# A change to a kernel

A Trainium2 kernel in raw Bass. Each change is traced through the code before it is run; then its result is given, and at the end why.

## The inputs

From the reference program:

~~~python
D_MODEL = 2048
BATCH = 1
SEQ = 256
DEPTH = 1
F32 = jnp.float32
CHUNK = 64
N_META = 16
N_MIXERS = 3
CONV_WIDTH = 31
MLA_HEADS = D_MODEL // 128
MLA_Q_LORA = D_MODEL // 4
MLA_KV_LORA = D_MODEL // 8
MLA_NOPE = 128
MLA_ROPE = 64
MLA_V = 128
ROPE_THETA = 10000.0
Q_BLOCK = 128
HGRN_HEAD_DIM = 128
HGRN_HEADS = D_MODEL // HGRN_HEAD_DIM
HGRN_BLOCK = 16
N_EXPERTS = 32
N_GROUPS = 4
EXPERTS_PER_GROUP = N_EXPERTS // N_GROUPS
TOP_K = 2
EXPERT_FF = D_MODEL // 4
MOE_BLOCK = 256
DEEPNORM_ALPHA = (2 * DEPTH) ** 0.25
DEEPNORM_BETA = (8 * DEPTH) ** -0.25
N_CONV_LAYERS = len(range(0, DEPTH, N_MIXERS))
N_MLA_LAYERS = len(range(1, DEPTH, N_MIXERS))
N_HGRN_LAYERS = len(range(2, DEPTH, N_MIXERS))
LN_EPS = 1e-5
RMS_EPS = 1e-6
kernel_name = 'hybrid_chunk_causal_conv_mla_hgrn2_moe'
~~~

The reference program's inputs, by name, type and shape:

~~~text
x: float32 [1, 256, 2048]
meta_tokens: float32 [16, 2048]
ln_mix_g: float32 [1, 2048]
ln_mix_b: float32 [1, 2048]
ln_ffn_g: float32 [1, 2048]
ln_ffn_b: float32 [1, 2048]
conv_pw1_w: float32 [1, 2048, 4096]
conv_pw1_b: float32 [1, 4096]
conv_dw_w: float32 [1, 31, 2048]
conv_dw_b: float32 [1, 2048]
conv_ln_g: float32 [1, 2048]
conv_ln_b: float32 [1, 2048]
conv_pw2_w: float32 [1, 2048, 2048]
conv_pw2_b: float32 [1, 2048]
mla_wdq: float32 [0, 2048, 512]
mla_q_norm_g: float32 [0, 512]
mla_wuq: float32 [0, 512, 3072]
mla_wdkv: float32 [0, 2048, 320]
mla_kv_norm_g: float32 [0, 256]
mla_wukv: float32 [0, 256, 4096]
mla_wo: float32 [0, 2048, 2048]
hgrn_w_in: float32 [0, 2048, 8192]
hgrn_lb_logits: float32 [1, 2048]
hgrn_norm_g: float32 [0, 128]
hgrn_wo: float32 [0, 2048, 2048]
router_w: float32 [2048, 32]
router_b: float32 [32]
moe_w_gate: float32 [1, 32, 2048, 512]
moe_w_up: float32 [1, 32, 2048, 512]
moe_w_down: float32 [1, 32, 512, 2048]
~~~

## The kernel

This version passes the check below. Parts that the changes do not touch are left out, as marked.

~~~python
import concourse.bass as bass
from concourse import mybir
from concourse.bass import ds
from contextlib import ExitStack
D = 2048
SEQ = 256
META = 16
LEN = META + SEQ
TAPS = 31
E = 32
GROUPS = 4
PER = E // GROUPS
FF = 512
P = 128
KT = D // P
TT = SEQ // P
SLOTS = 64
BLOCKS = SEQ // SLOTS
ALPHA = 2.0 ** 0.25
LN_EPS = 1e-5
PAD = TAPS - 1 - META
PAR = 5 + TAPS
RING = 12
RAW = 4
PARTS = 4
W1_CHUNKS = 2 * KT
W_CHUNKS = W1_CHUNKS + KT
QUAD = 4
QUADS = E // QUAD
# ... lines 30 to 32 left out
BEGUN = 2
SUMMED = 4
# ... lines 35 to 40 stand in the diff
SHIFT_TILES = KT - 2
SHIFTED = ((0, 4), (4, 8), (8, 12), (12, 14))
SQUARED = ((0, 4), (4, 8), (14, 15), (8, 12), (12, 14), (15, 16))
NORMED = ((0, 1), (1, 2), (2, 4), (4, 8), (8, 12), (12, 16))
def build(nc, xT_in, x_in, par_in, w1, w2, b2, ln1_g, ln1_b, ln2_g, ln2_b, rw_in, rb_in, wg, wu, wd, out):
    f32, bf16, u32, i32 = mybir.dt.float32, mybir.dt.bfloat16, mybir.dt.uint32, mybir.dt.int32
    f32r = mybir.dt.float32r
    ALU, ACT, AX = mybir.AluOpType, mybir.ActivationFunctionType, mybir.AxisListType
    ctx = ExitStack()
    with ctx:
        def sb(name, shape, dt=f32):
            return ctx.enter_context(nc.sbuf_tensor(name, shape, dt))
        def sem(name):
            return ctx.enter_context(nc.semaphore(name))
# ... lines 55 to 66 left out
        hT = xT[:, :, 0:SEQ]
        s_lo = under("s_lo", [P, KT, SEQ])
        conv = sb("conv", [P, KT, SEQ])
        x_hi = under("x_hi", [P, KT, LEN])
# ... lines 71 to 78 stand in the diff
        terms_r = under("terms_r", [P, TERMS, SEQ])
        terms = sb("terms", [P, TERMS, SEQ])
# ... lines 81 to 83 left out
        ones = sb("ones", [P, P])
        mean_w = sb("mean_w", [P, P])
        ident = sb("ident", [P, P])
# ... lines 87 to 90 left out
        before = sb("before", [P, P], bf16)
        ones_b = sb("ones_b", [P, P], bf16)
        rw = sb("rw", [P, KT * E])
        logit_parts = glu_sig[:, 0, 0:SEQ]
        norm_tmp = glu_sig[:, 1, 0:TT]
        rb = sb("rb", [P, E])
        stats = sb("stats", [P, TT, 4, 6])
        mv = sb("mv", [P, TT, 2])
        rstd = sb("rstd", [P, TT])
# ... lines 100 to 114 stand in the diff
        picked = sb("picked", [P, E])
        routed = sb("routed", [P, TT, E], bf16)
        rank = sb("rank", [P, TT, E])
        weight = sb("weight", [P, TT, E])
# ... lines 119 to 123 left out
        slot_no = sb("slot_no", [P, BLOCKS, SLOTS])
        pick = sb("pick", [P, TT, QUAD, SLOTS], f32r)
# ... lines 126 to 137 stand in the diff
        wd_end = wd.rearrange("e (f p) n -> e p f n", p=P)
        ps = ctx.enter_context(nc.psum_tensor("ps", [P, 8, 512], f32))
        def running(j):
            bank = 7 - j % 2
# ... lines 142 to 151 stand in the diff
        arrived_odd = sem("arrived_odd")
        first_used = sem("first_used")
        freed = [sem(f"freed{s}") for s in range(RING)]
        xT_in_s = [sem("xT_lo"), sem("xT_hi")]
        par_s, x_s, b2_s, gain_s, bias_s, rw_s, rb_s = (
            sem(n) for n in ("par_in", "x_in", "b2_in", "gain_in", "bias_in", "rw_in", "rb_in"))
# ... lines 158 to 162 left out
        w_used = sem("w_used")
        primed = sem("primed")
# ... lines 165 to 174 left out
        shift_ps, shifted = sem("shift_ps"), sem("shifted")
        centred = sem("centred")
        squared = sem("squared")
        var_in = sem("var_in")
# ... lines 179 to 181 left out
        pool_steps = sem("pool_steps")
        scaled = sem("scaled")
# ... lines 184 to 193 stand in the diff
        logit_sum = sem("logit_sum")
        scores_s = sem("scores")
# ... lines 196 to 199 left out
        weighted = sem("weighted")
# ... lines 201 to 203 left out
        x_sb = sem("x_sb")
# ... lines 205 to 215 left out
        total_0 = sem("total_0")
# ... lines 217 to 220 left out
        def wait(eng, s, value):
            if isinstance(value, int) and value <= 0:
                return
            eng.wait_ge(s, value)
# ... lines 225 to 277 left out
        def _(sp):
# ... lines 279 to 289 left out
            def pw2_chunk(k):
                n = W1_CHUNKS + k
                low_made(sp, n - RAW)
                sp.dma_start(ring[:, raw_slot(n), :], w2[k * P:(k + 1) * P, :]).then_inc(arrived[raw_slot(n)], 16)
# ... lines 294 to 299 stand in the diff
            for part in range(2):
                sp.dma_start(b2_rows[part:part + 1, :].bitcast(f32).rearrange("o (p k) -> o p k", k=KT),
                             b2_parts[:, part, :].bitcast(f32)).then_inc(b2_rows_s, 16)
            for k in range(RAW):
# ... lines 304 to 317 stand in the diff
                        for c in (2 * a, 2 * a + 1):
# ... lines 319 to 325 left out
                    src = w_v[ds(e, 1), a, :, :].rearrange("o p n -> (o p) n")
                    if (kind, a) == ("gate", 0) and in_advance(n):
                        continue
                    if (kind, a) == ("gate", 0) and not n_is_first(n):
                        odd = q % 2
                        sp.wait_ge(first_used, n)
# ... lines 332 to 335 left out
                    if in_halves(n) and kind != "down":
                        for half in range(2):
                            if (a, half) == (0, 1):
                                sp.wait_ge(first_used, n + 1)
# ... lines 340 to 382 left out
        def _(pool):
# ... lines 384 to 429 left out
            def shift_tiles(a, b):
                pool.wait_ge(kept, b)
                pool.wait_ge(shifted, 1)
                part = conv[:, a:b, :]
                nc.gpsimd.tensor_tensor(part, part, shift.rearrange("p (o t) -> p o t", o=1)
                                        .broadcast_to([P, b - a, SEQ]), ALU.subtract).then_inc(centred, 1)
            def inverse_root(count, dst, var):
                pool.wait_ge(var_ready, count)
                nc.gpsimd.tensor_tensor(dst, var, minus_half[:, 0:dst.shape[1]], ALU.pow).then_inc(root_made, 1)
# ... lines 439 to 449 left out
            for n in range(W1_CHUNKS + 2, W_CHUNKS):
# ... lines 451 to 462 stand in the diff
                cols = slice(c * 512, (c + 1) * 512)
                pool.wait_ge(scaled_r, c + 1)
                nc.gpsimd.tensor_tensor(result[:, 1, cols], result[:, 1, cols], bias[:, cols], ALU.add
                                        ).then_inc(out_pool, 1)
        @block.scalar
        def _(act):
            def preload(func):
                act.preload_act_table(func)
            def high(n, c):
                act.wait_ge(arrived[raw_slot(c)], 16 * (n - c) // RAW + 16 * (c // RAW) + 16)
                wait(act, w_used, n - PARTS + 1)
# ... lines 474 to 476 left out
            for half in range(2):
                high(half, half)
                act.wait_ge(xT_in_s[half], 16)
# ... lines 480 to 484 left out
            def gates_of(i):
                for j in range(4):
                    tile = 4 * i + j
                    last = isinstance(tile, int) and tile == KT - 1
                    at = tile * PAR
# ... lines 490 to 535 left out
            for c, (a, b) in enumerate(SQUARED):
# ... lines 537 to 540 left out
                nc.scalar.activation(squares[:, a:b, :], conv[:, a:b, :], ACT.Square).then_inc(squared, 1)
# ... lines 542 to 544 left out
            act.wait_ge(var_in, 1)
            nc.scalar.activation(rstd_c, var_c, ACT.Sqrt).then_inc(root, 1)
            preload(ACT.Silu)
            for k in range(KT):
# ... lines 549 to 551 left out
                nc.scalar.activation(conv[:, k, :], conv[:, k, :], ACT.Silu,
                                     scale=par[:, k * PAR + 3:k * PAR + 4],
# ... lines 554 to 580 stand in the diff
                    chunk_used(act, UP_END, n + 1)
                    wait(act, mid_done, n)
                    nc.scalar.activation(act_sb, ps_gu[:, q % 2 * 256:q % 2 * 256 + 256], ACT.Silu).then_inc(act_done, 1)
                    if q == QUAD - 1 and ends:
                        break
                    if q == QUAD - 1:
                        copy_x(i + 1)
                    chunk_used(act, DOWN_END, n + 1)
                    wait(act, add_ps, 8 * (2 * i + q // 2))
# ... lines 590 to 595 stand in the diff
            late = load_late(act)
# ... lines 597 to 624 left out
        def _(dve):
            n_step, n_root = [0], [0]
            def done(ins):
                n_step[0] += 1
                ins.then_inc(step, 1)
                dve.wait_ge(step, n_step[0])
# ... lines 631 to 662 left out
            def conv_tile(tile):
# ... lines 664 to 680 left out
                nc.vector.tensor_tensor(rest, sums_ab[0], rest, ALU.add).then_inc(taps, 1)
                dve.wait_ge(taps, count + DVE_TAPS + 1)
                if tile == KT - 1:
                    nc.vector.tensor_tensor(conv[:, tile, :], sums_ab[1], rest, ALU.add).then_inc(taps, 1)
                    return
                nc.vector.tensor_tensor(sums_ab[1], sums_ab[1], rest, ALU.add).then_inc(taps, 1)
                dve.wait_ge(taps, count + DVE_TAPS + 2)
                if tile >= SHIFT_TILES:
                    dve.wait_ge(shifted, 1)
                    nc.vector.tensor_tensor(conv[:, tile, :], sums_ab[1], shift, ALU.subtract).then_inc(taps, 1)
                elif tile == 0:
                    nc.vector.tensor_copy(total_c, sums_ab[1]).then_inc(taps, 1)
                else:
                    nc.vector.tensor_tensor(total_c, sums_ab[1], total_c, ALU.add).then_inc(taps, 1)
            make_u(0)
            for tile in range(KT):
                conv_tile(tile)
                if tile == 4:
# ... lines 699 to 704 stand in the diff
                a, b = NORMED[c]
                dve.wait_ge(centred, 4)
                part = conv[:, a:b, :]
                done(nc.vector.tensor_tensor(part, part, over_tiles(mean_sb, a, b), ALU.subtract))
            def scale_tiles(c):
                a, b = NORMED[c]
                part = conv[:, a:b, :]
                nc.vector.tensor_tensor(part, part, over_tiles(rstd_c, a, b), ALU.mult).then_inc(scaled, 1)
            def split_tiles(c):
                a, b = NORMED[c]
                dve.wait_ge(silu_c, b)
                nc.vector.tensor_copy(s_hi[:, a:b, :], conv[:, a:b, :]).then_inc(s_hi_s, 1)
                dve.wait_ge(s_hi_s, c + 1)
                nc.vector.tensor_tensor(s_lo[:, a:b, :], conv[:, a:b, :], s_hi[:, a:b, :].bitcast(f32),
                                        ALU.subtract).then_inc(s_lo_s, 1)
            dve.wait_ge(sums, 1)
            done(nc.vector.tensor_copy(mean_sb, ps_mean))
            done(nc.vector.tensor_tensor(newton, ps_mean, mean_sb, ALU.mult))
# ... lines 723 to 728 stand in the diff
            done(nc.vector.reciprocal(rstd_c, rstd_c))
# ... lines 730 to 733 left out
            for c in range(2, len(NORMED)):
                centre_tiles(c)
# ... lines 736 to 807 stand in the diff
                    sel[:, t, :].rearrange("p (g e) -> p g e", g=GROUPS),
                    gmark[:, t, :].rearrange("p (g o) -> p g o", o=1).broadcast_to([P, GROUPS, PER]), ALU.add)
            done(ins)
# ... lines 811 to 831 stand in the diff
                    pick[:, :, :, :],
                    slot_no[:, ds(block_of(QUAD * i), 1), :].rearrange("p (o i) s -> p o i s", o=1)
# ... lines 834 to 840 stand in the diff
                ins = nc.vector.tensor_scalar(more[:, b:b + 1], most[:, :], float(b * SLOTS), float(QUADS),
                                              ALU.is_gt, ALU.mult)
            done(ins)
            done(nc.vector.reduce_sum(quads_f[:, 0:1], more[:, :], AX.X))
            done(nc.vector.tensor_scalar(quads_f[:, 1:2], quads_f[:, 0:1], -1.0, None, ALU.add))
            done(nc.vector.tensor_scalar(quads_f[:, 2:3], quads_f[:, 0:1], 16.0, -24.0, ALU.mult, ALU.add))
# ... lines 847 to 852 stand in the diff
                                                   scale=1.0, scalar=0.0, op0=ALU.mult, op1=ALU.add,
                                                   accum_out=gates[:, k, t:t + 1]).then_inc(step, 1)
                    n_step[0] += 1
                    dve.wait_ge(step, n_step[0])
            done(nc.vector.tensor_tensor(gsum[:, :], gates[:, 0, :], gates[:, 1, :], ALU.add))
            done(nc.vector.reciprocal(gsum[:, :], gsum[:, :]))
            for k in range(2):
                ins = nc.vector.tensor_tensor(gates[:, k, :], gates[:, k, :], gsum[:, :], ALU.mult)
# ... lines 861 to 866 left out
            def add_rows(adds, banks):
                for k in banks:
                    dve.wait_ge(add_ps, adds + k + 1)
                    part = h[:, k // 4, k % 4 * 512:(k % 4 + 1) * 512]
                    nc.vector.tensor_tensor(part, part, ps_add[:, k % 2, :], ALU.add).then_inc(added, 1)
            def quad(i, ends=False, adds=None):
# ... lines 873 to 875 left out
                wait(dve, pT_ps, 2 * i)
                nc.vector.tensor_tensor(
                    pick_w[:, :, :, :], pick[:, :, :, :].bitcast(f32),
                    weight[:, :, ds(expert_of(QUAD * i), QUAD)].rearrange("p t (i o) -> p t i o", o=1)
                    .broadcast_to([P, TT, QUAD, SLOTS]), ALU.mult).then_inc(weighted, 1)
# ... lines 881 to 890 stand in the diff
                    combines = q % 2 == 0 and not (q == 0 and isinstance(i, int))
                    dve.wait_ge(act_done, n + 1)
                    wait(dve, midT_ps, n)
                    up = 256 - q % 2 * 256
                    nc.vector.tensor_tensor(mid, act_sb, ps_gu[:, up:up + 256], ALU.mult).then_inc(mid_done, 1)
# ... lines 896 to 902 left out
                    if q % 2 == 1:
                        dve.wait_ge(pT_ps, pair + 1)
                        wait(dve, add_ps, 8 * pair)
                        nc.vector.tensor_copy(pickT[:, :, :], ps_pT.rearrange("p (t c) -> p t c", t=TT)
# ... lines 907 to 912 stand in the diff
                                          ps_y[SLOTS:P, :, :].rearrange("p b n -> p (b n)")).then_inc(y_sb[1], 1)
# ... lines 914 to 932 left out
            def end_add(c):
                cols = slice(c * 512, (c + 1) * 512)
# ... lines 935 to 983 left out
        def _(pe):
# ... lines 985 to 1026 left out
            def squares_part(c):
                pe.wait_ge(squared, c + 1)
                for k in range(*SQUARED[c]):
                    mm = nc.tensor.matmul(ps_var, mean_w[:, :], squares[:, k, :], start=(k == 0),
# ... lines 1031 to 1039 left out
            nc.tensor.matmul(ps_shift, mean_w[:, :], total_c, start=True, stop=True).then_inc(shift_ps, 1)
            pe.wait_ge(b2_rows_s, 32)
# ... lines 1042 to 1047 stand in the diff
            for bank in range(2):
                prime_x(bank)
            pe.wait_ge(shifted, 1)
# ... lines 1051 to 1055 left out
            squares_part(5).then_inc(sums, 1)
            prime_x(3)
# ... lines 1058 to 1064 stand in the diff
            mm.then_inc(primed, 1)
            def pw2_part(t, k):
# ... lines 1067 to 1070 left out
                for at, (part, nb) in enumerate(order):
# ... lines 1072 to 1076 left out
                    mm = nc.tensor.matmul(ps[:, 4 * t + nb, :], s_part[:, k, t * P:(t + 1) * P],
                                          ring_r[:, slot, nb * 512:(nb + 1) * 512],
                                          start=False, stop=(k == KT - 1 and part == 2))
                    if k == KT - 1 and part == 2 and at < len(order) - (1 if t == 1 else 0):
                        mm.then_inc(pw2, 1)
                return mm
            for step_k in range(KT + PW2_LEAD):
# ... lines 1084 to 1088 left out
                if step_k >= PW2_LEAD:
                    k = step_k - PW2_LEAD
# ... lines 1091 to 1119 stand in the diff
            nc.tensor.matmul(ps[:, 2, E:2 * E], before[:, :], routed[:, 1, :], start=False, stop=True)
            nc.tensor.matmul(ps[:, 3, 0:E], ones_b[:, :], routed[:, 0, :], start=True, stop=False)
            nc.tensor.matmul(ps[:, 3, 0:E], ones_b[:, :], routed[:, 1, :], start=False, stop=True
                             ).then_inc(ranks_ps, 1)
            def gather(i, banks):
                pe.wait_ge(picked_s, i + 1)
                for b in banks:
                    wait(pe, x_sb, 8 * i + b - 1)
                    for kk in range(2):
                        for at, (part, t) in enumerate(((h_hi, 0), (h_hi, 1), (h_lo, 0), (h_lo, 1))):
                            mm = nc.tensor.matmul(ps_x[:, b % 2, kk * 256:(kk + 1) * 256],
                                                  part[:, t, 2 * b + kk, :],
# ... lines 1132 to 1137 stand in the diff
                pe.wait_ge(y_sb[0], rows)
                pe.wait_ge(y_sb[1], rows)
                pe.wait_ge(pT_sb, pairs)
                for k in banks:
                    t, cb = k // 4, k % 4
                    wait(pe, added, adds + max(k - 1, 0))
# ... lines 1144 to 1149 left out
            def end_down(c, n):
# ... lines 1151 to 1158 left out
                for f in range(4):
                    for g in range(2):
                        mm = nc.tensor.matmul(ps_y[g * SLOTS:(g + 1) * SLOTS, c % 2, 0:256],
# ... lines 1162 to 1173 left out
            def quad(i, ends=False, adds=None):
                if adds is None:
                    adds = 16 * i - 8 if not ends else last_adds
                for q in range(QUAD):
# ... lines 1178 to 1184 left out
                    for m in range(4):
# ... lines 1186 to 1201 left out
                        if q == 0:
                            pe.wait_ge(x_sb, 8 * i + 2 * m + 2)
                        for c in range(4):
                            for hh in range(2):
                                mm = nc.tensor.matmul(
# ... lines 1207 to 1210 left out
                        if m == 1:
                            mm.then_inc(first_used, 1)
# ... lines 1213 to 1219 stand in the diff
                        pe.wait_ge(weighted, i + 1)
                        wait(pe, pT_sb, pair)
                        for t in range(TT):
                            mm = nc.tensor.transpose(ps_pT[:, t * P:(t + 1) * P],
                                                     pick_w[:, t, q - 1:q + 1, :].rearrange("p i s -> p (i s)"),
                                                     ident[:, :])
                        mm.then_inc(pT_ps, 1)
# ... lines 1227 to 1229 left out
                    wait(pe, midT_sb, n)
                    for c in range(2):
                        src = mid[:, c * P:(c + 1) * P] if ends and q == QUAD - 1 else mid[:, c::2]
                        mm = nc.tensor.transpose(ps_mid[:, c * P:(c + 1) * P], src, ident[:, :])
                    mm.then_inc(midT_ps, 1)
# ... lines 1235 to 1247 left out
                    wait(pe, y_sb[0], n)
                    wait(pe, y_sb[1], n)
                    for f in range(4):
                        s = 8 + f
                        landed(8 + f // 2 * 2, n)
                        for nb in range(2):
                            for g in range(2):
                                mm = nc.tensor.matmul(ps_y[g * SLOTS:(g + 1) * SLOTS, nb, :],
                                                      midT[:, f % 2, (f // 2) * SLOTS:(f // 2 + 1) * SLOTS],
                                                      ring[:, s, g * 1024 + nb * 512:g * 1024 + (nb + 1) * 512],
# ... lines 1258 to 1266 stand in the diff
            late = load_late(pe)
            late_adds = load_late_adds(pe)
# ... lines 1269 to 1278 left out
def kernel(**inputs):
# ... lines 1280 to 1289 left out
    rw = inp["router_w"].reshape(KT, P, E).transpose(1, 0, 2).reshape(P, KT * E)
# ... lines 1291 to 1304 left out
~~~

## The check

Each version is built for the chip and then run in the instruction-level simulator with its race detector on. The run must end, and the outputs must be finite and agree with the reference within bounds. A version can fail by a data race, a semaphore race, a deadlock, NaN or inf, wrong values, a read of memory that it has not written, or a refusal by the build. The simulator fills memory that was never written with NaN and refuses most reads of bytes that still belong to an earlier tile.

## Change 1, to the kernel above

~~~diff
--- before.py
+++ after.py
@@ -35,6 +35,7 @@
 DVE_TAPS = TAPS - BEGUN - SUMMED
 AHEAD = 8
 WARM = 22
+AFTER_LOGITS = 12
 TERMS = 17
 PAIR_OF = (0, 1, 2, 1)
 TILE_OPS = DVE_TAPS + 3
@@ -71,8 +72,12 @@
         h = sb("h", [P, TT, D])
         gain_bias_r = under("gain_bias_r", [P, 2, D])
         b2_rows = gain_bias_r[0:2, 1, :]
-        gain_bias = sb("gain_bias", [P, 2, D])
-        gain, bias = gain_bias[:, 0, :], gain_bias[:, 1, :]
+        h_lo_all = sb("h_lo_all", [P, 2, D])
+        gain, bias = (conv[:, 8 * a:8 * a + 8, :].rearrange("p k t -> p (k t)") for a in range(2))
+        gain_cols, bias_cols = sb("gain_cols", [P, KT]), sb("bias_cols", [P, KT])
+        gain_k, bias_k = sb("gain_k", [P, KT]), sb("bias_k", [P, KT])
+        row_sums = sb("row_sums", [P, 2, E])
+        offset = sb("offset", [P, TT, E])
         par = sb("par", [P, KT * PAR])
         glu_sig = sb("glu_sig", [P, 2, LEN])
         u = sb("u", [P, 2, PAD + LEN])
@@ -100,15 +105,11 @@
         score = sb("score", [P, TT, E])
         sel = sb("sel", [P, TT, E])
         top8 = sb("top8", [P, TT, GROUPS, 8])
-        gscore = sb("gscore", [P, TT, GROUPS])
         gbest = sb("gbest", [P, TT])
-        gmark = sb("gmark", [P, TT, GROUPS])
-        gfirst = sb("gfirst", [P, TT])
         grank = sb("grank", [P, GROUPS])
         sel_in = sb("sel_in", [P, TT, E])
         best = sb("best", [P, TT, 8])
         best_at = sb("best_at", [P, TT, 8], u32)
-        best_f = sb("best_f", [P, TT, 2])
         hot = sb("hot", [P, 2, TT, E])
         gates = sb("gates", [P, 2, TT])
         gsum = sb("gsum", [P, TT])
@@ -126,12 +127,13 @@
         pick_w = sb("pick_w", [P, TT, QUAD, SLOTS])
         pickT = sb("pickT", [P, TT, P])
         h_hi = terms_r[:, 0:16, :].rearrange("p (t b) (a n) -> p t (b a) n", t=TT, a=2)
-        h_lo = s_lo[:, :, :].rearrange("p (t b) (a n) -> p t (b a) n", t=TT, a=2)
+        h_lo = gain_bias_r[:, :, :].rearrange("p t (k n) -> p t k n", n=P)
         def by_k(t, g):
             return h[:, t, g * 1024:(g + 1) * 1024].rearrange("p (n c) -> p c n", c=8)
-        xgT = gain_bias[:, :, :].rearrange("p a (k i s) -> p (a k) i s", i=QUAD, s=SLOTS)
+        xgT = conv[:, :, :].rearrange("p k (i s) -> p k i s", i=QUAD)
         y_all = sb("y", [P, D])
         y = y_all[:, :]
+        bias_rw = pick_w[:, :, :, :].rearrange("p t i s -> p (t i s)")
         act_sb, mid = u[:, 0, 0:256], u[:, 1, 0:256]
         midT = par[:, 0:256].rearrange("p (c s) -> p c s", c=2)
         result = ring[:, 0:TT, :]
@@ -142,10 +144,20 @@
             return ps[:, bank, 0:SEQ], ps[:, bank, SEQ:2 * SEQ]
         def products_of(j):
             return terms[:, SUMMED * (j % 2):SUMMED * (j % 2) + SUMMED, :]
+        ps_sums = ps[:, 5, SEQ:SEQ + 2 * E]
+        ps_raw = ps[:, 6, 0:TT * E].rearrange("p (t e) -> p t e", t=TT)
+        ps_score, ps_hot, ps_rank0 = (ps[:, 7, a * TT * E:(a + 1) * TT * E].rearrange("p (t e) -> p t e", t=TT)
+                                      for a in range(3))
+        small = 3 * TT * E
+        gscore, gmark = (ps[:, 7, small + a * TT * GROUPS:small + (a + 1) * TT * GROUPS]
+                         .rearrange("p (t g) -> p t g", t=TT) for a in range(2))
+        gfirst = ps[:, 7, small + 2 * TT * GROUPS:small + 2 * TT * GROUPS + TT]
+        best_f = ps[:, 7, small + 32:small + 32 + 2 * TT].rearrange("p (t k) -> p t k", t=TT)
         ps_shift, ps_mean, ps_var = ps[:, 5, 0:SEQ], ps[:, 5, 0:SEQ], ps[:, 4, 0:SEQ]
         ps_end = ps[:, 4:6, :]
         ps_gain = ps[:, 0:3, :]
         SCALED_BANK = (6, 7, 3, 4)
+        ROWS_BANK = (6, 4)
         ps_gu, ps_mid, ps_pT = ps[:, 0, :], ps[:, 1, 0:256], ps[:, 1, 256:512]
         ps_y, ps_x, ps_add = ps[:, 2:4, :], ps[:, 4:6, :], ps[:, 6:8, :]
         arrived = [sem(f"arrived{s}") for s in range(RING)]
@@ -184,10 +196,14 @@
         silu_c = sem("silu_c")
         pw2 = sem("pw2")
         step = sem("step")
-        h_ready = sem("h_ready")
+        cols_s = sem("cols_in")
+        rows_sum_in, sums_ps, sums_sb = sem("rows_sum_in"), sem("sums_ps"), sem("sums_sb")
+        raw_sb = sem("raw_sb")
+        rows_ps = sem("rows_ps")
+        normed = sem("normed")
         hT_ps = sem("hT_ps")
         hT_sb = sem("hT_sb")
-        h_hi_0, h_lo_0, h_split_1 = sem("h_hi_0"), sem("h_lo_0"), sem("h_split_1")
+        h_hi_s, h_lo_s = sem("h_hi"), sem("h_lo")
         logits_T = sem("logits_T")
         logits = sem("logits")
         logit_sb = sem("logit_sb")
@@ -294,6 +310,14 @@
             xT_v = xT_in.rearrange("(k p) t -> p k t", p=P)
             pw1_chunks(0, xT_v)
             sp.dma_start(b2_cols[:, :], b2.rearrange("o (p k) -> (o p) k", k=KT)).then_inc(b2_s, 16)
+            sp.dma_start(rw[:, :], rw_in).then_inc(rw_s, 16)
+            sp.dma_start(rb[:, :], rb_in.broadcast_to([P, E])).then_inc(rb_s, 16)
+            for dst, src in ((gain_cols, ln1_g), (bias_cols, ln1_b)):
+                sp.dma_start(dst[:, :], src.rearrange("o (k p) -> p (o k)", p=P),
+                             allow_slow_non_contiguous=True).then_inc(cols_s, 16)
+            for dst, src in ((gain_k, ln1_g), (bias_k, ln1_b)):
+                sp.dma_start(dst[:, :].rearrange("p (g c) -> p g c", g=2),
+                             src.rearrange("o (g p c) -> p (o g) c", g=2, c=8)).then_inc(cols_s, 16)
             with sp.Fori(1, KT // 4) as i:
                 pw1_chunks(i)
             sp.wait_ge(b2_lo, 1)
@@ -304,14 +328,8 @@
                 pw2_chunk(k)
             sp.wait_ge(w_used, W1_CHUNKS)
             sp.dma_start(h[:, :, :], x_in.rearrange("(t p) d -> p t d", p=P)).then_inc(x_s, 16)
-            sp.dma_start(gain, ln1_g.broadcast_to([P, D])).then_inc(gain_s, 16)
-            sp.dma_start(rw[:, :], rw_in).then_inc(rw_s, 16)
-            sp.dma_start(rb[:, :], rb_in.broadcast_to([P, E])).then_inc(rb_s, 16)
             for k in range(RAW, KT):
                 pw2_chunk(k)
-                if k == RAW + 3:
-                    sp.wait_ge(primed, 1)
-                    sp.dma_start(bias, ln1_b.broadcast_to([P, D])).then_inc(bias_s, 16)
             def expert_chunks(n, e, q, ends=False):
                 for kind, a, s in LOADS:
                     if ends and kind == "down":
@@ -451,12 +469,13 @@
                 low(n, n % 4)
             for t in range(TT):
                 inverse_root(1 + t, rstd[:, t:t + 1], mv[:, t, 1:2])
-            pool.wait_ge(h_hi_0, 2)
-            pool.wait_ge(w_used, W_CHUNKS)
-            for g in range(2):
+            pool.wait_ge(primed, 1)
+            for n in range(4):
+                t, g = n % 2, n // 2
                 part = slice(8 * g, 8 * g + 8)
-                nc.gpsimd.tensor_tensor(h_lo[:, 0, part, :], by_k(0, g), h_hi[:, 0, part, :].bitcast(f32),
-                                        ALU.subtract).then_inc(h_lo_0, 1)
+                pool.wait_ge(h_hi_s, n + 1)
+                nc.gpsimd.tensor_tensor(h_lo[:, t, part, :], by_k(t, g), h_hi[:, t, part, :].bitcast(f32),
+                                        ALU.subtract).then_inc(h_lo_s, 1)
             inverse_root(1 + TT, rstd[:, :], mv[:, :, 1])
             pool.wait_ge(bias2_s, 16)
             for c in range(4):
@@ -554,27 +573,42 @@
                                      bias=par[:, k * PAR + 4:k * PAR + 5]).then_inc(silu_c, 1)
             for n in range(W1_CHUNKS + PARTS + 1, W_CHUNKS):
                 high(n, n)
+            preload(ACT.Sigmoid)
+            for n in range(4 * TT):
+                if n < 7:
+                    act.wait_ge(pw2, n + 1)
+                else:
+                    act.wait_ge(w_used, W_CHUNKS)
+                nc.scalar.activation(h[:, n // 4, n % 4 * 512:(n % 4 + 1) * 512], ps[:, n, :], ACT.Copy
+                                     ).then_inc(raw_sb, 1)
             for n in range(4):
                 t, half = n // 2, n % 2
-                if n == 2:
-                    for g in range(2):
-                        nc.scalar.activation(h_hi[:, 0, 8 * g:8 * g + 8, :], by_k(0, g), ACT.Copy).then_inc(h_hi_0, 1)
-                    act.wait_ge(logits, 1)
-                    nc.scalar.activation(logit_parts[:, 0:P], ps[:, 0, 0:P], ACT.Copy).then_inc(logit_sb, 1)
                 act.wait_ge(hT_ps, n + 1)
                 nc.scalar.activation(hT[:, 8 * half:8 * half + 8, t * P:(t + 1) * P],
                                      ps[:, 4 * t + 2 * half:4 * t + 2 * half + 2, :]
                                      .rearrange("p b (k c) -> p (b k) c", c=P), ACT.Copy).then_inc(hT_sb, 1)
-            preload(ACT.Sigmoid)
+            act.wait_ge(logits, 1)
+            nc.scalar.activation(logit_parts[:, 0:P], ps[:, 0, 0:P], ACT.Copy).then_inc(logit_sb, 1)
+            def high_rows(n):
+                t, g = n % 2, n // 2
+                act.wait_ge(normed, t + 1)
+                nc.scalar.activation(h_hi[:, t, 8 * g:8 * g + 8, :], by_k(t, g), ACT.Copy).then_inc(h_hi_s, 1)
+            high_rows(0)
             act.wait_ge(logit_sum, 1)
-            nc.scalar.activation(score[:, :, :], score[:, :, :], ACT.Sigmoid).then_inc(scores_s, 1)
+            nc.scalar.activation(ps_score, ps_raw, ACT.Sigmoid).then_inc(scores_s, 1)
+            nc.scalar.activation(score[:, :, :], ps_raw, ACT.Sigmoid).then_inc(scores_s, 1)
+            for n in range(1, 4):
+                high_rows(n)
             preload(ACT.Silu)
             def copy_x(i):
                 chunk_used(act, UP_END, QUAD * i)
                 for b in range(8):
                     act.wait_ge(x_ps, 8 * i + b + 1)
-                    nc.scalar.activation(xgT[:, 2 * b:2 * b + 2, :, :], ps_x[:, b % 2, :].rearrange(
-                        "p (k i s) -> p k i s", k=2, s=SLOTS), ACT.Copy).then_inc(x_sb, 1)
+                    for k in (2 * b, 2 * b + 1):
+                        ins = nc.scalar.activation(xgT[:, k, :, :].rearrange("p i s -> p (i s)"),
+                                                   ps_x[:, b % 2, k % 2 * 256:(k % 2 + 1) * 256], ACT.Identity,
+                                                   scale=gain_k[:, k:k + 1], bias=bias_k[:, k:k + 1])
+                    ins.then_inc(x_sb, 1)
             def quad(i, ends=False):
                 for q in range(QUAD):
                     n = QUAD * i + q
@@ -590,6 +624,7 @@
                     half = slice(q % 2 * SLOTS, (q % 2 + 1) * SLOTS)
                     nc.scalar.activation(y[half, 0:1024], ps_y[0:SLOTS, :, :].rearrange("p b n -> p (b n)"), ACT.Copy
                                          ).then_inc(y_sb[0], 1)
+            act.wait_ge(cols_s, 64)
             copy_x(0)
             quad(0)
             quads = load_quads(act)
@@ -699,6 +734,12 @@
                     dve.wait_ge(b2_hi, 1)
                     nc.vector.tensor_tensor(b2_parts[:, 1, :], b2_cols[:, :], b2_parts[:, 0, :].bitcast(f32),
                                             ALU.subtract).then_inc(b2_lo, 1)
+                    dve.wait_ge(rw_s, 16)
+                    dve.wait_ge(cols_s, 64)
+                    rw_k = rw[:, :].rearrange("p (k e) -> p k e", e=E)
+                    for cols, dst in ((bias_cols, bias_rw.rearrange("p (k e) -> p k e", e=E)), (gain_cols, rw_k)):
+                        nc.vector.tensor_tensor(dst, rw_k, cols[:, :].rearrange("p (k o) -> p k o", o=1)
+                                                .broadcast_to([P, KT, E]), ALU.mult).then_inc(rows_sum_in, 1)
             def over_tiles(row, a, b):
                 return row.rearrange("p (o t) -> p o t", o=1).broadcast_to([P, b - a, SEQ])
             def centre_tiles(c):
@@ -723,6 +764,8 @@
             dve.wait_ge(sums, 2)
             nc.vector.scalar_tensor_tensor(out=var_c, in0=ps_var, scalar=LN_EPS, in1=newton,
                                            op0=ALU.add, op1=ALU.subtract).then_inc(var_in, 1)
+            dve.wait_ge(sums_ps, 1)
+            nc.vector.tensor_copy(row_sums[:, :, :].rearrange("p a e -> p (a e)"), ps_sums).then_inc(sums_sb, 1)
             for c in range(2):
                 centre_tiles(c)
             dve.wait_ge(root, 1)
@@ -736,72 +779,57 @@
                 scale_tiles(c)
                 split_tiles(c - 1)
             split_tiles(len(NORMED) - 1)
-            def norm_stats(t, src, bank_done):
+            def norm_stats(t):
                 for c in range(4):
-                    bank_done(c)
-                    ins = nc.vector.bn_stats(stats[:, t, c, :], src[:, c])
+                    dve.wait_ge(raw_sb, 4 * t + c + 1)
+                    ins = nc.vector.bn_stats(stats[:, t, c, :], h[:, t, c * 512:(c + 1) * 512])
                 done(ins)
                 done(nc.vector.bn_aggr(mv[:, t, :], stats[:, t, :, :].rearrange("p c s -> p (c s)")))
                 nc.vector.tensor_scalar(mv[:, t, 1:2], mv[:, t, 1:2], LN_EPS, None, ALU.add).then_inc(var_ready, 1)
+            def logit_offset(t):
                 inverse_root(rstd[:, t:t + 1], mv[:, t, 1:2], norm_tmp)
-            def norm_apply(t, ready, src, scaled_by_gain, dst):
-                first = []
-                for c in range(5):
-                    if c < 4:
-                        nc.vector.scalar_tensor_tensor(out=scaled_by_gain[:, c, :], in0=src[:, c, :],
-                                                       scalar=mv[:, t, 0:1], in1=gain[:, c * 512:(c + 1) * 512],
-                                                       op0=ALU.subtract, op1=ALU.mult).then_inc(step, 1)
-                        n_step[0] += 1
-                        first.append(n_step[0])
-                    if c > 0:
-                        cols = slice((c - 1) * 512, c * 512)
-                        dve.wait_ge(step, first[c - 1])
-                        nc.vector.scalar_tensor_tensor(out=dst[:, cols], in0=scaled_by_gain[:, c - 1, :],
-                                                       scalar=rstd[:, t:t + 1], in1=bias[:, cols],
-                                                       op0=ALU.mult, op1=ALU.add).then_inc(ready, 1)
-            dve.wait_ge(gain_s, 16)
-            dve.wait_ge(bias_s, 16)
-            for t in range(TT):
-                def bank_done(c):
-                    if 4 * t + c < 7:
-                        dve.wait_ge(pw2, 4 * t + c + 1)
-                    else:
-                        dve.wait_ge(w_used, W_CHUNKS)
-                norm_stats(t, ps[:, 4 * t:4 * t + 4, :], bank_done)
-                banks = ps[:, 4 * t:4 * t + 4, :]
-                norm_apply(t, h_ready, banks, banks, h[:, t, :])
-            dve.wait_ge(h_ready, 4 * TT)
-            for g in range(2):
-                nc.vector.tensor_copy(h_hi[:, 1, 8 * g:8 * g + 8, :], by_k(1, g)).then_inc(h_split_1, 1)
-            for g in range(2):
-                part = slice(8 * g, 8 * g + 8)
-                dve.wait_ge(h_split_1, g + 1)
-                nc.vector.tensor_tensor(h_lo[:, 1, part, :], by_k(1, g), h_hi[:, 1, part, :].bitcast(f32), ALU.subtract
-                                        ).then_inc(h_split_1, 1)
+                done(nc.vector.tensor_scalar(offset[:, t, :], row_sums[:, 1, :], mv[:, t, 0:1], rstd[:, t:t + 1],
+                                             ALU.mult, ALU.mult))
+                done(nc.vector.tensor_tensor(offset[:, t, :], row_sums[:, 0, :], offset[:, t, :], ALU.subtract))
+            def normalise(t):
+                dve.wait_ge(hT_ps, 2 + 2 * t)
+                nc.vector.tensor_scalar(h[:, t, :], h[:, t, :], mv[:, t, 0:1], rstd[:, t:t + 1],
+                                        ALU.subtract, ALU.mult).then_inc(normed, 1)
+            dve.wait_ge(sums_sb, 1)
+            norm_stats(0)
+            logit_offset(0)
+            norm_stats(1)
+            normalise(0)
+            logit_offset(1)
+            normalise(1)
             dve.wait_ge(logits, 2)
             nc.vector.tensor_copy(logit_parts[:, P:2 * P], ps[:, 1, 0:P]).then_inc(logit_sb, 1)
             dve.wait_ge(logits_T, 1)
-            nc.vector.tensor_reduce(score[:, :, :], ps[:, 2, 0:SEQ].rearrange("p (t g e) -> p t e g", t=TT, g=4),
-                                    AX.X, ALU.add).then_inc(logit_sum, 1)
+            done(nc.vector.tensor_reduce(ps_raw, ps[:, 2, 0:SEQ].rearrange("p (t g e) -> p t e g", t=TT, g=4),
+                                         AX.X, ALU.add))
+            for t in range(TT):
+                ins = nc.vector.scalar_tensor_tensor(out=ps_raw[:, t, :], in0=ps_raw[:, t, :], scalar=rstd[:, t:t + 1],
+                                                     in1=offset[:, t, :], op0=ALU.mult, op1=ALU.add)
+            ins.then_inc(logit_sum, 1)
             dve.wait_ge(consts, N_CONSTS)
             dve.wait_ge(rb_s, 16)
             dve.wait_ge(scores_s, 1)
             rb_b = rb[:, :].rearrange("p (o e) -> p o e", o=1).broadcast_to([P, TT, E])
-            done(nc.vector.tensor_tensor(sel[:, :, :], score[:, :, :], rb_b, ALU.add))
+            done(nc.vector.tensor_tensor(sel[:, :, :], ps_score, rb_b, ALU.add))
             for t in range(TT):
                 for g in range(GROUPS):
                     ins = nc.vector.max(top8[:, t, g, :], sel[:, t, g * PER:(g + 1) * PER])
             done(ins)
-            done(nc.vector.tensor_tensor(gscore[:, :, :], top8[:, :, :, 0], top8[:, :, :, 1], ALU.add))
-            done(nc.vector.tensor_reduce(gbest[:, :], gscore[:, :, :], AX.X, ALU.max))
+            done(nc.vector.tensor_reduce(gscore, top8[:, :, :, 0:2], AX.X, ALU.add))
+            done(nc.vector.tensor_reduce(gbest[:, :], gscore, AX.X, ALU.max))
             gb = gbest[:, :].rearrange("p (t o) -> p t o", o=1).broadcast_to([P, TT, GROUPS])
             gr = grank[:, :].rearrange("p (o g) -> p o g", o=1).broadcast_to([P, TT, GROUPS])
-            done(nc.vector.tensor_tensor(gmark[:, :, :], gscore[:, :, :], gb, ALU.is_equal))
-            done(nc.vector.tensor_tensor(gmark[:, :, :], gmark[:, :, :], gr, ALU.mult))
-            done(nc.vector.tensor_reduce(gfirst[:, :], gmark[:, :, :], AX.X, ALU.max))
-            gf = gfirst[:, :].rearrange("p (t o) -> p t o", o=1).broadcast_to([P, TT, GROUPS])
-            done(nc.vector.tensor_tensor(gmark[:, :, :], gr, gf, ALU.is_equal))
-            done(nc.vector.tensor_scalar(gmark[:, :, :], gmark[:, :, :], -1.0, 1e30, ALU.add, ALU.mult))
+            done(nc.vector.tensor_tensor(gmark, gscore, gb, ALU.is_equal))
+            done(nc.vector.tensor_tensor(gmark, gmark, gr, ALU.mult))
+            done(nc.vector.tensor_reduce(gfirst, gmark, AX.X, ALU.max))
+            gf = gfirst.rearrange("p (t o) -> p t o", o=1).broadcast_to([P, TT, GROUPS])
+            done(nc.vector.tensor_tensor(gmark, gr, gf, ALU.is_equal))
+            done(nc.vector.tensor_scalar(gmark, gmark, -1.0, 1e30, ALU.add, ALU.mult))
             for t in range(TT):
                 ins = nc.vector.tensor_tensor(
                     sel_in[:, t, :].rearrange("p (g e) -> p g e", g=GROUPS),
@@ -811,21 +839,21 @@
             for t in range(TT):
                 done(nc.vector.max(best[:, t, :], sel_in[:, t, :]))
                 done(nc.vector.max_index(best_at[:, t, :], best[:, t, :], sel_in[:, t, :]))
-            done(nc.vector.tensor_copy(best_f[:, :, :], best_at[:, :, 0:2]))
+            done(nc.vector.tensor_copy(best_f, best_at[:, :, 0:2]))
             no_b = expert_no[:, :].rearrange("p (o e) -> p o e", o=1).broadcast_to([P, TT, E])
             for k in range(2):
-                ins = nc.vector.tensor_tensor(hot[:, k, :, :], no_b,
+                ins = nc.vector.tensor_tensor((ps_hot, hot[:, 1, :, :])[k], no_b,
                                               best_f[:, :, k:k + 1].broadcast_to([P, TT, E]), ALU.is_equal)
             done(ins)
-            nc.vector.tensor_tensor(routed[:, :, :], hot[:, 0, :, :], hot[:, 1, :, :], ALU.add
+            nc.vector.tensor_tensor(routed[:, :, :], ps_hot, hot[:, 1, :, :], ALU.add
                                     ).then_inc(routed_s, 1)
             dve.wait_ge(routed_s, 1)
             dve.wait_ge(ranks_ps, 1)
             ps_rank = ps[:, 2, 0:TT * E].rearrange("p (t e) -> p t e", t=TT)
-            done(nc.vector.scalar_tensor_tensor(out=rank[:, :, :], in0=ps_rank, scalar=1.0,
+            done(nc.vector.scalar_tensor_tensor(out=ps_rank0, in0=ps_rank, scalar=1.0,
                                                 in1=routed[:, :, :], op0=ALU.add, op1=ALU.mult))
-            done(nc.vector.tensor_scalar(rank[:, :, :], rank[:, :, :], -1.0, None, ALU.add))
-            def pick_slots(i):
+            done(nc.vector.tensor_scalar(ps_rank0, ps_rank0, -1.0, None, ALU.add))
+            def pick_slots(i, rank=rank):
                 wait(dve, x_ps, 8 * i)
                 wait(dve, weighted, i)
                 nc.vector.tensor_tensor(
@@ -834,7 +862,9 @@
                     .broadcast_to([P, TT, QUAD, SLOTS]),
                     rank[:, :, ds(expert_of(QUAD * i), QUAD)].rearrange("p t (i o) -> p t i o", o=1)
                     .broadcast_to([P, TT, QUAD, SLOTS]), ALU.is_equal).then_inc(picked_s, 1)
-            pick_slots(0)
+            pick_slots(0, rank=ps_rank0)
+            done(nc.vector.tensor_copy(rank[:, :, :], ps_rank0))
+            done(nc.vector.tensor_copy(hot[:, 0, :, :], ps_hot))
             done(nc.vector.reduce_max(most[:, :], ps[:, 3, 0:E], AX.X))
             nc.vector.memset(more[:, 0:1], float(QUADS))
             for b in range(1, BLOCKS):
@@ -847,6 +877,7 @@
             done(nc.vector.tensor_scalar(quads_f[:, 3:4], quads_f[:, 0:1], float(MID_QUAD - QUADS), None, ALU.add))
             done(nc.vector.tensor_scalar(quads_f[:, 4:5], quads_f[:, 3:4], 16.0, -8.0, ALU.mult, ALU.add))
             nc.vector.tensor_copy(quads_i[:, :], quads_f[:, :]).then_inc(pairs_s, 1)
+            dve.wait_ge(scores_s, 2)
             for k in range(2):
                 for t in range(TT):
                     nc.vector.tensor_tensor_reduce(out=picked[:, :], in0=score[:, t, :], in1=hot[:, k, t, :],
@@ -881,10 +912,7 @@
                 if not ends:
                     pick_slots(i + 1)
                 if isinstance(i, int):
-                    dve.wait_ge(h_lo_0, 2)
-                    dve.wait_ge(h_split_1, 4)
-                    nc.vector.tensor_scalar(h[:, :, :], h[:, :, :], ALPHA, None, ALU.mult).then_inc(total_0, 1)
-                    dve.wait_ge(total_0, 1)
+                    dve.wait_ge(h_lo_s, 4)
                 for q in range(QUAD):
                     n = QUAD * i + q
                     pair = 2 * i + q // 2
@@ -907,6 +935,17 @@
                                               ).then_inc(pT_sb, 1)
                     if q == QUAD - 1 and ends:
                         break
+                    if isinstance(i, int) and q < 2:
+                        dve.wait_ge(rows_ps, q + 1)
+                        part = h[:, :, q * 1024:(q + 1) * 1024]
+                        gain_1, bias_1 = (ps[:, bank:bank + 2, :].rearrange("p (o b) n -> p o (b n)", o=1)
+                                          .broadcast_to([P, TT, 1024]) for bank in ROWS_BANK)
+                        nc.vector.scalar_tensor_tensor(out=part, in0=part, scalar=ALPHA, in1=gain_1,
+                                                       op0=ALU.mult, op1=ALU.mult).then_inc(total_0, 1)
+                        dve.wait_ge(total_0, 2 * q + 1)
+                        nc.vector.scalar_tensor_tensor(out=part, in0=bias_1, scalar=ALPHA, in1=part,
+                                                       op0=ALU.mult, op1=ALU.add).then_inc(total_0, 1)
+                        dve.wait_ge(total_0, 2 * q + 2)
                     chunk_used(dve, DOWN_END, n + 1)
                     wait(dve, add_ps, 8 * pair)
                     nc.vector.tensor_copy(y[q % 2 * SLOTS:(q % 2 + 1) * SLOTS, 1024:2048],
@@ -1042,6 +1081,12 @@
             pe.wait_ge(made, KT)
             for bank in range(4):
                 prime_bias(bank)
+            pe.wait_ge(rows_sum_in, 2)
+            for a, part in enumerate((bias_rw, rw[:, :])):
+                for k in range(KT):
+                    mm = nc.tensor.matmul(ps_sums[:, a * E:(a + 1) * E], ones[:, :], part[:, k * E:(k + 1) * E],
+                                          start=(k == 0), stop=(k == KT - 1))
+            mm.then_inc(sums_ps, 1)
             for c in range(2):
                 squares_part(c)
             pe.wait_ge(x_s, 16)
@@ -1058,7 +1103,7 @@
             for bank in (6, 7):
                 prime_bias(bank)
                 prime_x(bank)
-            pe.wait_ge(var_in, 1)
+            pe.wait_ge(sums_sb, 1)
             for bank in (4, 5):
                 prime_bias(bank)
                 mm = prime_x(bank)
@@ -1091,29 +1136,28 @@
                     pw2_part(1, k).then_inc(w_used, 1)
             def keep_clock(count):
                 for _ in range(count):
-                    mm = nc.tensor.matmul(ps[:, 3, :], ident[:, :], h[:, 0, 0:512], start=True, stop=True)
+                    mm = nc.tensor.matmul(ps[:, 3, 0:P], ones[:, :], ones[:, :], start=True, stop=True)
                 return mm
-            pe.wait_ge(rw_s, 16)
             for t in range(TT):
                 for k in range(KT):
                     if k % 4 == 0:
-                        pe.wait_ge(h_ready, 4 * t + k // 4 + 1)
+                        pe.wait_ge(raw_sb, 4 * t + k // 4 + 1)
                     mm = nc.tensor.transpose(ps[:, 4 * t + k // 4, (k % 4) * P:(k % 4 + 1) * P],
                                              h[:, t, k * P:(k + 1) * P], ident[:, :])
                     if k % 8 == 7:
                         mm.then_inc(hT_ps, 1)
+            for t in range(TT):
                 pe.wait_ge(hT_sb, 2 + 2 * t)
                 for k in range(KT):
                     cg = k % 4
                     mm = nc.tensor.matmul(ps[cg * E:(cg + 1) * E, t, 0:P], rw[:, k * E:(k + 1) * E],
                                           hT[:, k, t * P:(t + 1) * P], start=(k < 4), stop=(k >= KT - 4))
                 mm.then_inc(logits, 1)
+            for t in range(TT):
                 pe.wait_ge(logit_sb, t + 1)
                 mm = nc.tensor.transpose(ps[:, 2, t * P:(t + 1) * P], logit_parts[:, t * P:(t + 1) * P], ident[:, :])
-                if t == 0:
-                    keep_clock(4)
             mm.then_inc(logits_T, 1)
-            keep_clock(4).then_inc(first_used, 1)
+            keep_clock(AFTER_LOGITS).then_inc(first_used, 1)
             pe.wait_ge(routed_s, 1)
             nc.tensor.matmul(ps[:, 2, 0:E], before[:, :], routed[:, 0, :], start=True, stop=True)
             nc.tensor.matmul(ps[:, 2, E:2 * E], ones_b[:, :], routed[:, 0, :], start=True, stop=False)
@@ -1132,6 +1176,15 @@
                                                   pick[:, t, :, :].rearrange("p i s -> p (i s)"),
                                                   start=(at == 0), stop=(at == 3))
                     mm.then_inc(x_ps, 1)
+            def rows_part(half):
+                wait(pe, total_0, 2 * half)
+                for bank, cols in zip(ROWS_BANK, (gain_cols, bias_cols)):
+                    for k in range(8):
+                        at = 8 * half + k
+                        mm = nc.tensor.matmul(ps[:, bank + k // 4, k % 4 * P:(k % 4 + 1) * P],
+                                              cols[:, at:at + 1].broadcast_to([P, P]), ident[:, :],
+                                              start=True, stop=True)
+                mm.then_inc(rows_ps, 1)
             def landed(s, n):
                 pe.wait_ge(arrived[s], 16 * (landed_before(s) + n) + 16)
             def combine(rows, pairs, adds, banks):
@@ -1213,7 +1266,16 @@
                         elif half == 1 or n_is_first(n):
                             mm.then_inc(freed[s + 2], 1)
                         if n_is_first(n) and m < 2:
+                            if m == 0:
+                                pe.wait_ge(h_lo_s, 4)
                             gather(0, range(4 + 2 * m, 6 + 2 * m))
+                    if isinstance(i, int) and q < 2:
+                        if q == 0:
+                            pe.wait_ge(x_sb, 8)
+                            pe.wait_ge(weighted, 1)
+                        rows_part(q)
+                    if isinstance(i, int) and q == 2:
+                        pe.wait_ge(total_0, 4)
                     if combines:
                         combine(n, pair, (adds, 16 * i)[q // 2], range(0, 4))
                     if q % 2 == 1:
@@ -1258,9 +1320,7 @@
                                                       start=(f == 0), stop=(f == 3))
                         if f % 2 == 1:
                             mm.then_inc(freed[s], 1)
-            pe.wait_ge(h_hi_0, 2)
-            pe.wait_ge(h_split_1, 4)
-            pe.wait_ge(h_lo_0, 2)
+            pe.wait_ge(h_lo_s, 2)
             gather(0, range(0, 4))
             quad(0)
             quads = load_quads(pe)
~~~

### Trace

1. The diff, in order.
- `AFTER_LOGITS = 12` is a new constant.
- `gain_bias` becomes `h_lo_all`. `gain`, `bias` and `xgT` move onto `conv`. New SBUF: `gain_cols`, `bias_cols`, `gain_k`, `bias_k`, `row_sums`, `offset`.
- `gscore`, `gmark`, `gfirst` and `best_f` move to PSUM bank 7. `h_lo` moves to `gain_bias_r`, and `bias_rw` lies on `pick_w`.
- `ps_sums` is in bank 5, `ps_raw` in bank 6, and `ps_score`, `ps_hot`, `ps_rank0` in bank 7.
- Semaphores: `h_ready` and the split ones leave; `cols_s`, `rows_sum_in`, `sums_ps`, `sums_sb`, `raw_sb`, `rows_ps`, `normed`, `h_hi_s`, `h_lo_s` enter.
- SP: router and column loads come early; the broadcast gain and bias loads go.
- Pool: all four `h_lo` parts.
- ACT: eight raw copies to `h`, four `hT` copies, the logit copy, two sigmoids, `high_rows`, and gain and bias inside `copy_x`.
- DVE: scaled `rw`, sums, statistics, offset, normalise, logit fix-up, routing in PSUM, residual rows.
- PE: sums matmuls, both transposes then both logits then both logit transposes, and `rows_part`.

2. Scaled router weights. `cols_s` gets four increments of 16, and DVE waits for 64, so the order of the four does not matter. The first product reads `rw` into `bias_rw` and the second rewrites `rw` in place. `pick_w` has 2·4·64 = 512 elements, which equals KT·E = 512. PE waits `rows_sum_in` 2 before reading either. These operands have a writer before their reader.

3. Bank 5 sums. `ps_shift` is bank 5, columns 0:256, and `ps_sums` is columns 256:320 of the same bank. PE issues the shift matmul, bias priming, then the `ps_sums` matmuls; its printed `pe.wait_ge(shifted, 1)` comes after these. Is the copy of `ps_shift` finished by then? The intervening printed waits are `b2_rows_s`, `made` and `rows_sum_in` 2. The increment site of `made` and the reader of `ps_shift` are left out. The Trainium skill's PSUM page says engines on the same bank and quadrant collide even at different columns. This place stays open as a possible fault.

4. Raw rows. ACT copies bank n to `h` after `pw2` n+1 for n = 0..6, and after `w_used` at W_CHUNKS = 48 for n = 7. PE transposes bank 4t + k//4 after `raw_sb` reaches 4t + k//4 + 1. At t=0, k=0 it needs 1; at t=1, k=0 it needs 5; at k=12 it needs 8. Each overwritten bank has been copied. The statistics read SBUF and wait the same counts. `normalise(t)` waits `hT_ps` 2 or 4, so the transposes have read `h`.

5. Logits. `hT_ps` reaches 4 after all transposes. ACT makes four `hT` copies, and PE waits `hT_sb` 2 then 4. The t=0 product goes to bank 0 and t=1 to bank 1; both old contents are copied by then.

6. The two copies into `logit_parts`. ACT runs `act.wait_ge(logits, 1)`, copies bank 0 to columns 0:128, and increments `logit_sb`. DVE runs `dve.wait_ge(logits, 2)`, copies bank 1 to columns 128:256, and increments `logit_sb` too. PE runs `pe.wait_ge(logit_sb, t + 1)` before transposing columns t·128 onward. Can DVE's increment satisfy the wait for 1?

7. Before the change, PE's loop was: logits(0), wait `logit_sb` 1, transpose, and only then logits(1). DVE could not pass `logits` 2 until PE had passed `logit_sb` 1, so ACT's increment had to be the first. Now one loop produces `logits` 1 and 2, and a second loop waits 1 and 2. After logits(1), ACT and DVE are both released.

8. Is another edge present? DVE's `normalise(1)` waits `hT_ps` 4, a PE event. Its `logits` 2 implies `hT_sb` 4, hence ACT's four `hT` copies, but ACT's logit copy is later on its own queue. DVE's other ACT-side waits before the copy are `raw_sb` counts, earlier still. `scores_s` is waited later. Nothing orders the two increments.

9. By hand: `logits` = 2, ACT delayed, DVE copies and makes `logit_sb` = 1. PE passes `wait_ge(logit_sb, 1)` and transposes columns 0:128, which ACT has not written. In the usual timing ACT is probably first, since `logits` 1 comes a whole product earlier. The wait is nevertheless one that either of two unordered increments can meet. It occurs at every run of this section, whatever values result.

10. Routing in PSUM. `ps_raw` in bank 6 is written by DVE after `logits_T`, which follows `hT_sb` 4, so the bank is copied. ACT's first sigmoid goes to bank 7 and increments `scores_s` to 1; its second reads bank 6 and writes `score`, awaited with 2. DVE uses bank 7 meanwhile, a different bank. Each two-tensor DVE instruction has at most one PSUM input: `ps_score` with `rb_b`, `gscore` with `gb`, `ps_hot` with `hot[:, 1]`, `ps_rank` with `routed`. The fp32 outputs are legal in PSUM.

11. Split rows. `h_hi_s` follows t = n%2, g = n//2, so `h_lo_s` 2 means g=0 for both t. Gather banks 0 to 3 read column tiles 0 to 7, which is g=0; banks 4 to 7 wait for 4. Pool waits `primed` before overwriting `b2_rows`. Both halves are covered.

12. Residual rows. `rows_part(0)` waits `x_sb` 8, so banks 4 and 5 are free, and `weighted` 1, so DVE has left bank 7. `rows_part(1)` waits `total_0` 2, which DVE reaches at q=0. At q=2 PE waits `total_0` 4, which DVE reaches at q=1 before its `y` copy. The in-place residual instructions each take one SBUF and one PSUM tensor, and no cycle appears.

13. Weighing. The forecast is a semaphore race on `logit_sb`: the wait for 1 lost the order that the old interleaving gave. The bank 5 placement in step 3 would be met sooner, but it rests on lines left out and is only possible. The stale `logit_parts` read is the data consequence of the same semaphore fault, so the semaphore verdict ranks first.

Verdict before the run: it fails with a semaphore race (chance of passing: 8 in 100).

### Result

The version failed with a data race.

~~~text
PsumBankConflict: PSUM bank conflict (core 0): PE WRITE(ps) and the earlier Activation READ(ps) both use PSUM bank 5, partitions 0-31, and nothing orders them: the earlier instruction is Activation instruction #160 and engine PE is only synchronized with Activation instructions through #159.
Prior Instruction I-1393 : ACT Activation wait:S[shift_ps]>=1 out=[dt.float32@terms_set+3072:[[4352, 128], [1, 256]]] in=[dt.float32@ps_set+2560:[[4096, 128], [1, 256]], 0, 1.1428571428571428, 0] func=ActivationFunctionType.Copy  update:S[shifted]++1
Current Instruction I-4909 :  PE Matmult wait:S[rows_sum_in]>=2 out=[dt.float32@ps_set+2816:[[4096, 128], [1, 32]]] in=[dt.float32@pick_w_set:[[512, 128], [1, 32]], dt.float32@ones_set:[[128, 128], [1, 128]]] start_tensor_calc=True stop_tensor_calc=False tile_size=(128, 128) tile_position=(0, 0) 
~~~

## Trying a fix

Step 3 found it: PE's first `ps_sums` matmul follows `rows_sum_in` 2, while Activation #160, `ps_shift` into `shift`, also holds bank 5 and PE is synchronized only through #159. Steps 6 to 8 give a second unordered pair, on `logit_sb`; both need an edge.

~~~diff
--- before.py
+++ after.py
@@ -804,4 +804,5 @@
             normalise(1)
             dve.wait_ge(logits, 2)
+            dve.wait_ge(logit_sb, 1)
             nc.vector.tensor_copy(logit_parts[:, P:2 * P], ps[:, 1, 0:P]).then_inc(logit_sb, 1)
             dve.wait_ge(logits_T, 1)
@@ -1083,4 +1084,5 @@
                 prime_bias(bank)
             pe.wait_ge(rows_sum_in, 2)
+            pe.wait_ge(shifted, 1)
             for a, part in enumerate((bias_rw, rw[:, :])):
                 for k in range(KT):
~~~

`shifted` is raised by the very ACT instruction that reads bank 5 and needs only `shift_ps`, which PE has already raised, so no cycle arises. DVE's `logit_sb` increment now follows ACT's, which needs only `logits` 1, so PE's wait for 1 means ACT's copy. No memory is added. The risk left is a further bank or count fault, in the large rearrangement or in left-out lines, that the early stop hid. Chance of passing: 77 in 100.

The patched version passed the check.

The run confirms that the patched version, not run on a chip, passes the check. The patch cures the bank 5 fault by a real order, and it gives up letting the sums start before ACT's `ps_shift` copy ends. The `logit_sb` wait orders DVE's copy behind ACT's and gives up their overlap; no run tested that hunk alone, so its need rests on the printed waits: DVE's increment was ordered neither after PE's wait for 1 nor after ACT's increment. The words "needs only" above are too strong. Each ACT copy also stands behind ACT's earlier work: the logit copy comes after the four `hT` copies, which need `hT_ps` 4, and the lines before the `ps_shift` copy are left out, so for that wait the absence of a cycle rests on the passing run. PE could instead wait for both increments before its first logit transpose.

## Why change 1 failed

The rule is in the message and on the Trainium skill's PSUM page: two engines that access one bank and quadrant at the same time collide even at disjoint columns. On a chip, overlap raises an error and mostly gives the reader wrong data; whether these two overlap is not run.

Before the change, the printed PE writes between the shift matmul and `pe.wait_ge(shifted, 1)` went to banks 0 to 3 and to `ps_var` in bank 4, so that later wait was early enough.

The trace in hindsight. Step 3 had the place and the rule, then left it "open as a possible fault" because the increment site of `made` and the reader of `ps_shift` are left out. The printed code was enough to hold the fault likely: `shifted` follows `shift_ps`, which PE raises shortly before, and PE still carries its own later wait on `shifted`, a sign that the earlier waits did not supply that order.

Step 13 admitted the place "would be met sooner" yet ranked it below `logit_sb`, though step 9 itself expected ACT usually to be first there. The bank conflict is an absent ordering, which the race detector reports on this schedule.

Steps 6 to 9 describe a second fault that follows from the printed waits, but no run reported it: the first run stopped earlier, and the patched version already held the wait against it. Step 8's finding decides it, though its list of DVE's ACT-side waits is short: `b2_hi`, `shifted`, `root` and `silu_c`, among others, are waited for too, all for ACT work before the logit copy, so the finding stands. Steps 4, 5, 10, 11 and 12 hold.

To carry over. When a new PSUM tensor is placed in the free columns of a bank already in use, find, for every other engine that reads or writes the same bank and quadrants, what orders its accesses against the new ones, before or after, whichever columns they use.
